# A change to a kernel

A Trainium2 kernel in raw Bass. Each change is traced through the code before it is run; then its result is given, and at the end why.

## The inputs

From the reference program:

~~~python
D_MODEL = 1024
BATCH = 1
SEQ = 1024
DEPTH = 1
DEC_BATCH = 8
DEC_SEQ = 1
PAST_LEN = 8192
PAGE_SIZE = 128
POOL_WIDTH = D_MODEL // 2
POOL_WINDOWS = (2, 4, 8, 16)
N_POOL_GROUPS = len(POOL_WINDOWS)
POOL_GROUP_DIM = POOL_WIDTH // N_POOL_GROUPS
POOL_STATE_LEN = max(POOL_WINDOWS) - 1
N_HEADS = 8
QK_NOPE_DIM = 64
QK_ROPE_DIM = 32
QK_HEAD_DIM = QK_NOPE_DIM + QK_ROPE_DIM
V_HEAD_DIM = 64
MLA_WIDTH = N_HEADS * V_HEAD_DIM
Q_LORA_RANK = 384
KV_LORA_RANK = 256
MIX_WIDTH = POOL_WIDTH + MLA_WIDTH
IN_WIDTH = POOL_WIDTH + Q_LORA_RANK + KV_LORA_RANK + QK_ROPE_DIM
D_FF = 2816
CONV_WIDTH = 3
CONV_STATE_LEN = CONV_WIDTH - 1
ROPE_BASE = 10000.0
RMS_EPS = 1e-6
Q_BLOCK = 128
kernel_name = "hymba_pool_mla_convffn_step"
~~~

The reference program's inputs, by name, type and shape:

~~~text
x_prompt: float32 [1, 1024, 1024]
x_sample: float32 [8, 1, 1024]
cache_ckv: float32 [1, 640, 128, 256]
cache_kpe: float32 [1, 640, 128, 32]
state_pool: float32 [1, 8, 15, 512]
state_conv: float32 [1, 8, 2, 2816]
page_table: int32 [8, 64]
g_mix: float32 [1, 1024]
w_in: float32 [1, 1024, 1184]
g_q_a: float32 [1, 384]
w_uq: float32 [1, 384, 768]
g_qn: float32 [1, 80]
g_kv_a: float32 [1, 256]
w_uk: float32 [1, 256, 8, 64]
g_kn: float32 [1, 80]
w_uv: float32 [1, 256, 8, 64]
w_pool: float32 [1, 4, 128, 128]
s_pool: float32 [1, 512]
g_out: float32 [1, 1024]
w_o: float32 [1, 1024, 1024]
g_ffn: float32 [1, 1024]
w_gate: float32 [1, 1024, 2816]
w_up: float32 [1, 1024, 2816]
conv_w: float32 [1, 3, 2816]
conv_b: float32 [1, 2816]
w_down: float32 [1, 2816, 1024]
~~~

## The kernel

This version passes the check below. Parts that the changes do not touch are left out, as marked.

~~~python
from contextlib import ExitStack
import numpy as np
import concourse.bass as bass
from concourse import mybir
F32 = mybir.dt.float32
F32R = mybir.dt.float32r
I32 = mybir.dt.int32
ALU = mybir.AluOpType
ACT = mybir.ActivationFunctionType
AX = mybir.AxisListType
P = 128
D = 1024
DC = D // P
SEQ = 1024
NB = 8
PAST = 8192
PAGE = 128
TOK = SEQ + NB
NT = SEQ // P + 1
PT = NT - 1
# ... lines 21 to 23 left out
NH, DN, DR, DV = 8, 64, 32, 64
DH = DN + DR
HR = DR // 2
RQ = 384
RK = 256
INW = PW + RQ + RK + DR
MIX = PW + NH * DV
FF = 2816
FC = FF // P
# ... lines 33 to 38 left out
def row_broadcast(ap, n):
    return bass.AP(ap.tensor, ap.offset, [[0, P], [1, n]])
# ... lines 41 to 51 left out
class Ctx:
    def __init__(self, nc, stack, tag):
        self.nc, self.stack, self.tag = nc, stack, tag
    def sb(self, name, shape, dt=F32, side="left"):
        return self.stack.enter_context(self.nc.sbuf_tensor(f"{self.tag}_{name}", shape, dt, side=side))
    def at(self, name, shape, dt, offset):
        return self.nc.alloc_sbuf_tensor_at(f"{self.tag}_{name}", shape, dt, offset=offset)
    def ps(self, name, shape, dt=F32):
        return self.stack.enter_context(self.nc.psum_tensor(f"{self.tag}_{name}", shape, dt))
    def sem(self, name):
        return SEMAPHORES.alloc(self.nc, f"{self.tag}_{name}")
POST = [(0, 1, 0) for _ in range(NT)]
class Steps:
    def __init__(self, eng, sem, base=None):
        self.eng, self.sem, self.n, self.base = eng, sem, 0, base
    def __call__(self, ins):
        self.n += 1
        ins.then_inc(self.sem, 1)
        self.wait(self.n)
    def mark(self, ins):
        self.n += 1
        ins.then_inc(self.sem, 1)
        return self.n
    def wait(self, n):
        self.eng.wait_ge(self.sem, n if self.base is None else self.base + n)
def newton_rsqrt(dve, step, out, mean, guess, tmp):
    step(dve.tensor_tensor(tmp, guess, guess, ALU.mult))
    step(dve.tensor_tensor(tmp, tmp, mean, ALU.mult))
    step(dve.tensor_scalar(tmp, tmp, -0.5, 1.5, ALU.mult, ALU.add))
    return dve.tensor_tensor(out, tmp, guess, ALU.mult)
def project_in(nc, io, keep):
    WB = 4
# ... lines 84 to 89 left out
        w_hi = c.sb("w_hi", [P, DC, INW], F32R)
        w_lo = c.sb("w_lo", [P, DC, INW], F32R)
# ... lines 92 to 115 left out
        w_in = [c.sem(f"w_in{n}") for n in range(WB)]
# ... lines 117 to 124 left out
        act_step, dve_step, pool_step = c.sem("act_step"), c.sem("dve_step"), c.sem("pool_step")
# ... lines 126 to 130 left out
        squared, gl_done = c.sem("squared"), c.sem("gl_done")
# ... lines 132 to 137 left out
        block = stack.enter_context(nc.Block(no_gpsimd_drain=True))
# ... lines 139 to 436 left out
def make_heads(nc, io, keep):
    with ExitStack() as stack:
        c = Ctx(nc, stack, "hd")
        w_uq = c.sb("w_uq", [P, RQ // P, NH * DH])
        w_uk, w_uv = keep.w_uk, keep.w_uv
# ... lines 442 to 451 left out
        ss = c.sb("ss", [P, 2, NH])
# ... lines 453 to 466 left out
        T = c.ps("T", [P, 2, 512])
        consts, w_uq_in = c.sem("consts"), c.sem("w_uq_in")
        projected, units, unit_out = c.sem("projected"), c.sem("units"), c.sem("unit_out")
        squared, summed, guessed = c.sem("squared"), c.sem("summed"), c.sem("guessed")
        q_scaled, k_ready, rotated = c.sem("q_scaled"), c.sem("k_ready"), c.sem("rotated")
        act_step, dve_step, pool_step = c.sem("act_step"), c.sem("dve_step"), c.sem("pool_step")
        gains = c.sem("gains")
        state_turned, state_kept = c.sem("state_turned"), c.sem("state_kept")
        windows, sample_d = c.sem("windows"), c.sem("sample_d")
# ... lines 476 to 482 stand in the diff
        def _(sp):
            col = lambda ap, a, n: ap[0, a:a + n].rearrange("(p o) -> p o", o=1)
            sp.dma_start(w_uq[:], io["w_uq"][0].rearrange("(c p) n -> p c n", p=P)).then_inc(w_uq_in, 16)
            sp.dma_start(state, io["state_pool"][0].rearrange("b r c -> (b r) c")).then_inc(consts, 16)
            sp.dma_start(w_pool[:], io["w_pool"][0].rearrange("g c d -> c g d")).then_inc(consts, 16)
            sp.dma_start(counts[:], io["counts"]).then_inc(consts, 16)
            with nc.allow_non_contiguous_dma(reason="gains as columns, a few hundred values"):
                sp.dma_start(s_pool[:], io["s_pool"][0].rearrange("(g p) -> p g", p=P)).then_inc(consts, 16)
                for j, name in enumerate(("g_qn", "g_kn")):
                    sp.dma_start(g_col[0:DN + HR, j:j + 1], col(io[name], 0, DN + HR)).then_inc(consts, 16)
                    sp.dma_start(g_col[DN + HR:DH, j:j + 1], col(io[name], DN, HR)).then_inc(consts, 16)
            for j, name in enumerate(("g_qn", "g_kn")):
                sp.dma_start(g_row[:, j, 0:DN + HR], row_broadcast(io[name], DN + HR)).then_inc(consts, 16)
# ... lines 496 to 560 left out
        def _(act):
# ... lines 562 to 583 left out
            def keep_units(i, us):
                for u in us:
# ... lines 586 to 590 left out
                    heads = t[0:DH, :].rearrange("p (h t) -> p h t", t=P)
                    hs = slice(4 * ((u - 1) % 2), 4 * ((u - 1) % 2) + 4)
                    cols = slice(i * P, (i + 1) * P) if i < PT else slice(SEQ, TOK)
                    m = P if i < PT else NB
                    if u == 0:
                        nc.scalar.activation(keep.v[:, i, :], t[:, :], ACT.Copy).then_inc(unit_out, 1)
                    elif u < 3:
                        nc.scalar.activation(keep.kT[:, hs, cols], heads[:, :, 0:m], ACT.Copy).then_inc(unit_out, 1)
# ... lines 599 to 606 stand in the diff
                if i >= 1:
# ... lines 608 to 625 left out
        def _(dve):
# ... lines 627 to 677 left out
            dve.wait_ge(units, 5 * PT)
            step(nc.vector.tensor_tensor(keep.q_s[:], q_nat[0:NB, b], g_row[0:NB, 0:1, :].to_broadcast([NB, NH, DH]),
# ... lines 680 to 685 stand in the diff
            pool.wait_ge(consts, 16 * NCONST)
# ... lines 687 to 698 left out
            def window(g):
                src = keep.uT[:, g, :]
                for j in range(g + 1):
# ... lines 702 to 704 left out
                    src = dst
# ... lines 706 to 711 left out
            for i in range(NT):
# ... lines 713 to 718 stand in the diff
        causal = c.sb("causal", [P, P])
# ... lines 720 to 724 left out
        S = c.ps("S", [P, 2, SEQ])
        T = c.ps("T", [P, 2, 512])
        O = c.ps("O", [P, 2, 512])
        mask_in = c.sem("mask_in")
        scored, masked, maxed, exped, normed = (c.sem(n) for n in ("scored", "masked", "maxed", "exped", "normed"))
        inverted = c.sem("inverted")
# ... lines 731 to 736 stand in the diff
        first_unit = [next(u for u, (m, _, _) in enumerate(units) if m == n) for n in range(len(items))] + [len(units)]
        block = stack.enter_context(nc.Block(no_gpsimd_drain=True))
        @block.sync
        def _(sp):
            sp.dma_start(causal[:], io["causal"]).then_inc(mask_in, 16)
            sp.dma_start(keep.mixed_dram[:, 0:4, :], keep.mixT[:, 0:4, :]).then_inc(stored, 16)
            for hp in range(NH // 2):
# ... lines 744 to 749 stand in the diff
# ... lines 750 to 820 left out
        def _(act):
# ... lines 822 to 829 left out
            def keep_p(n):
                if n % 2 == 0 and n >= 4:
                    act.wait_ge(mixed, n // 2 - 1)
                for u in range(first_unit[n], first_unit[n + 1]):
                    act.wait_ge(turned, u + 1)
                    dst, src = keep_unit(u)
                    nc.scalar.activation(dst, src, ACT.Copy).then_inc(kept, 1)
            def keep_out(s):
                hp, i, _ = items[2 * s]
# ... lines 839 to 848 stand in the diff
            keep_out(len(items) // 2 - 1)
CHUNK = P * 8
# ... lines 851 to 875 stand in the diff
        slot_in = keep.slot_in
        near = nc.sbuf_base
        lat = (c.sb("lat0", [P, CHUNKS, 8 * RK]), c.at("lat1", [P, CHUNKS, 8 * RK], F32, nc.sbuf_top))
# ... lines 879 to 901 stand in the diff
        m_hi = (c.at("m0_hi", [P, DC, P], F32R, small), m1_hi)
        w_raw = [c.at(f"w_raw{n}", [P, D // 2], F32, small + 4 * D + 2 * D * n) for n in range(2)]
        assert 8 * D <= 4 * (EXTRA + CELLS)
        cut = [0, RAWS, RAWS + TILES * NH, RAWS + 2 * TILES * NH, CELLS]
        raw, rot, ss = (cells[:, :, cut[n]:cut[n + 1]].rearrange("p a (t h) -> p a t h", h=NH) for n in range(3))
# ... lines 907 to 909 left out
        kpe_sq = c.sb("kpe_sq", [P, 8, DR])
# ... lines 911 to 926 left out
        m_s_lo = c.at("m_s_lo", [P, DC, NB], F32R, squares_at + 8 * DC * NB)
        eps, mix_mean, mix_log, mix_guess, r_mix, x_mean, x_log, x_guess, r_x1, ssx = (
# ... lines 929 to 944 stand in the diff
# ... lines 945 to 949 left out
# ... lines 950 to 961 stand in the diff
        m_in = [c.sem(f"m_in{n}") for n in range(3)]
        x_in = [c.sem(f"x_in{n}") for n in range(XS)]
        stored = [c.sem(f"stored{n}") for n in range(XS)]
# ... lines 965 to 979 left out
        mixed_lo = lambda i: m_s_lo if i == PT else m_lo[i % 3]
        width = lambda i: NB if i == PT else P
# ... lines 982 to 1002 stand in the diff
            sp.wait_ge(probs_done, NB - 1)
            for j in range(2 * DC):
# ... lines 1005 to 1039 left out
        def sequences(eng, body, last=None):
# ... lines 1041 to 1087 left out
        def _(pe):
# ... lines 1089 to 1110 left out
            def keys(par, b, n):
                pe.wait_ge(lo_done, b * PAIRS + n + 1)
                for t in range(2):
                    if n >= 1 or b > 0:
# ... lines 1115 to 1131 stand in the diff
                for g in range(2):
                    last = nc.tensor.matmul(KP[:, (2 + g) * P:(3 + g) * P], kpeT[:, g, :], q_pe[:, par, :],
# ... lines 1134 to 1177 left out
            def project(i, a):
                n = width(i)
                pe.wait_ge(m_lo_done, i + 1)
# ... lines 1181 to 1187 stand in the diff
                        for g in range(2):
# ... lines 1189 to 1237 left out
            for n in range(4):
                for j in range(4):
                    h, ck = divmod(4 * n + j, 2)
                    last = nc.tensor.transpose(W[0:DN, n, j * P:(j + 1) * P], keep.w_uk[:, ck, h * DN:(h + 1) * DN],
                                               keep.ident[:])
# ... lines 1243 to 1255 stand in the diff
            pe.wait_ge(prepared, 1)
            pe.wait_ge(consts, 16)
            sequences(pe, sequence)
            for i in range(NT):
                project(i, 0)
# ... lines 1261 to 1273 left out
        def _(act):
            def sequence(par, b, r):
                later = b > 0
                for n in range(PAIRS):
# ... lines 1278 to 1290 left out
                    elif later:
# ... lines 1292 to 1297 stand in the diff
                        if n == 25:
# ... lines 1299 to 1335 left out
            def hidden_hi(i):
# ... lines 1337 to 1339 left out
                for u in range(2):
                    act.wait_ge(h_turned, 2 * i + u + 1)
                    nc.scalar.activation(keep.h_hi[:, 4 * u:4 * u + 4, i * P:i * P + n],
                                         T[:, u, :].rearrange("p (c t) -> p c t", t=P)[:, :, 0:n],
                                         ACT.Copy).then_inc(h_hi_done, 1)
            def rotary_turned(par, b, n):
                act.wait_ge(pe_turned, b * CHUNKS + n + 1)
                if n >= 1 or b > 0:
                    act.wait_ge(pe_scored, b * CHUNKS + n)
# ... lines 1349 to 1362 stand in the diff
                act.wait_ge(act_step, b + 1 + part)
                nc.scalar.activation(guess[:, a:z], tmp[:, a:z], ACT.Exp, scale=-0.5).then_inc(guessed, 1)
            def exp(par, b):
# ... lines 1366 to 1368 left out
                nc.scalar.activation(probs[:], raw[:, par], ACT.Exp).then_inc(probs_done, 1)
            act.wait_ge(w_turned, 4)
            for ck in range(2):
# ... lines 1372 to 1385 stand in the diff
                split_w_o(j)
                if j == 2 * DC - 2:
# ... lines 1388 to 1393 left out
            for i in range(NT):
# ... lines 1395 to 1399 left out
                if i == FOLD_AT:
                    act.wait_ge(folded, 1)
                    act.wait_ge(sums_read, 1)
                    nc.scalar.activation(ctxT.rearrange("p c h b -> p b c h"), F, ACT.Copy).then_inc(fold_out, 1)
                if i + 2 < NT:
                    square_mixed(i + 2)
                    split_mixed(i + 2)
# ... lines 1407 to 1424 stand in the diff
                    dve.wait_ge(hi_done, b * PAIRS + n + 1)
                    if n >= 2 or later:
                        dve.wait_ge(keyed, b * TILES + 2 * n - 2)
                    nc.vector.tensor_tensor(lo[:, n % 2], TT[:, n % 2, :].rearrange("p (t c k) -> p t c k", t=2, c=2),
# ... lines 1429 to 1436 stand in the diff
                        rotary_scores(par, b, n // 4)
# ... lines 1438 to 1465 left out
            def add(i, a):
                n = width(i)
                xs = x[i % XS][0:n]
                if a == 0:
                    dve.wait_ge(x_in[i % XS], 16 * (i // XS + 1))
# ... lines 1471 to 1478 stand in the diff
                dve.wait_ge(x_guessed, i + 1)
                steps(nc.vector.tensor_scalar(x_mean[0:n], ssx[0:n, i:i + 1], 1.0 / D, EPS, ALU.mult, ALU.add))
# ... lines 1481 to 1499 left out
            def head_norm():
                dve.wait_ge(head_out, 1)
                nc.vector.tensor_tensor(out.rearrange("p (h d) -> p h d", d=DV), O.rearrange("p (h d) -> p h d", d=DV),
                                        inv.unsqueeze(2).to_broadcast([NB, NH, DV]), ALU.mult).then_inc(head_normed, 1)
            def head_keep():
                dve.wait_ge(head_turned, 1)
                nc.vector.tensor_copy(m_s[:, 4:8, :].rearrange("p g b -> p (g b)"), OT).then_inc(head_kept, 1)
# ... lines 1507 to 1516 stand in the diff
                                      KP[:, 2 * P:4 * P].rearrange("p (g k) -> p g k", g=2)[:, :, 0:4 * NH])\
                  .then_inc(pe_out, 1)
                dve.wait_ge(kpe_squared, b * CHUNKS + n + 1)
# ... lines 1520 to 1553 left out
            nc.vector.tensor_tensor(keep.s_new[0:NB], mine, off, ALU.add)
# ... lines 1555 to 1575 stand in the diff
                split_w_o(j)
# ... lines 1577 to 1608 left out
        raw = (keep.gate_raw, c.sb("up_raw", [P, DC, P])[:])
        w_hi = c.sb("w_hi", [P, 2, DC, P], F32R)
        w_lo = c.sb("w_lo", [P, 2, DC, P], F32R)
# ... lines 1612 to 1615 left out
        rows = keep.gT[0:20, FC - 3:FC, :].rearrange("p c t -> p (c t)")[:, 0:FF]
        GU = c.ps("GU", [P, 6, 512])
        T = c.ps("T", [P, FC, 20])
# ... lines 1619 to 1626 left out
        block = stack.enter_context(nc.Block(no_gpsimd_drain=True))
# ... lines 1628 to 1633 left out
        def _(sp):
            def load(kind, f):
                w = io[("w_gate", "w_up")[kind]][0].rearrange("(k p) n -> p k n", p=P)
                sp.dma_start(raw[kind], w[:, :, bass.ds(f * P, P)]).then_inc(raw_in[kind], 16)
            load(1, 0)
            sp.dma_start(rows[0:16, :], io["state_conv"][0].rearrange("b r c -> (b r) c")).then_inc(rows_in, 16)
            sp.dma_start(rows[16:19, :], io["conv_w"][0]).then_inc(rows_in, 16)
            sp.dma_start(rows[19:20, :], io["conv_b"]).then_inc(rows_in, 16)
            for par in range(2):
                sp.dma_start(keep.down_raw[:, par, :], io["w_down"][0, par * P:(par + 1) * P, :])\
                  .then_inc(keep.down_in[par], 16)
            with sp.Fori(1, FC) as f:
                for kind in range(2):
                    sp.wait_ge(lo_done[kind], f)
                    load(kind, f)
        @block.tensor
        def _(pe):
            def chunk(f, first, last):
                for kind in range(2):
                    pe.wait_ge(lo_done[kind], f + 1)
                    if not first:
                        pe.wait_ge((gate_copied, multiplied)[kind], f)
                    for k in range(DC):
                        for n, (w, h) in enumerate(((w_hi, keep.h_hi), (w_hi, keep.h_lo), (w_lo, keep.h_hi))):
                            for j in range(3):
                                ins = nc.tensor.matmul(GU[:, 3 * kind + j, 0:F3], w[:, kind, k, :],
                                                       h[:, k, j * F3:(j + 1) * F3], start=(k == 0 and n == 0),
                                                       stop=(k == DC - 1 and n == 2))
                    ins.then_inc(ready[kind], 1)
                    if first and kind == 0:
                        pe.wait_ge(rows_in, 48)
                        for n in range(FC):
                            ins = nc.tensor.transpose(T[:, n, :], rows[:, n * P:(n + 1) * P], keep.ident[0:20, 0:20])
                        ins.then_inc(turned, 1)
            chunks(pe, chunk)
# ... lines 1669 to 1750 left out
        RING = 6
        CHUNKS_ALL = [(q, f) for q in range(PASSES) for f in range(FC)]
        more = c.sb("raw", [P, RING - 2, D])
        raw = [keep.down_raw[:, 0, :], keep.down_raw[:, 1, :]] + [more[:, n, :] for n in range(RING - 2)]
        w_hi = c.sb("w_hi", [P, 2, D], F32R)
        w_lo = c.sb("w_lo", [P, 2, D], F32R)
# ... lines 1757 to 1760 left out
        OUT = c.ps("OUT", [P, TILE3, 2, 512])
        T = c.ps("T", [P, 2, 512])
        w_in = [*keep.down_in, *(c.sem(f"w_in{n}") for n in range(2, RING))]
# ... lines 1764 to 1774 left out
        block = stack.enter_context(nc.Block(no_gpsimd_drain=True))
# ... lines 1776 to 1782 left out
        def _(sp):
            for m, (q, f) in enumerate(CHUNKS_ALL):
                if m < 2:
                    continue
                if m >= RING:
                    sp.wait_ge(w_lo_done, m - RING + 1)
                    if 0 <= m - RING - DECODE * FC < FC:
                        sp.wait_ge(used_s, m - RING - DECODE * FC + 1)
                sp.dma_start(raw[m % RING], io["w_down"][0, f * P:(f + 1) * P, :]).then_inc(w_in[m % RING], 16)
# ... lines 1792 to 1869 left out
        def _(act):
            def keep_new(us):
                for u in us:
                    a, z = NEW[u]
                    act.wait_ge(new_turned, u + 1)
                    nc.scalar.activation(new_rows[:, a * P:z * P], T[0:2 + NB, u % 2, 0:(z - a) * P], ACT.Copy)\
                      .then_inc(new_kept, 1)
            for m, (q, f) in enumerate(CHUNKS_ALL):
                a, z = RUNS[q]
                b = m % 2
                landed(act, m)
                if m >= 2:
                    act.wait_ge(used, m - 1)
                nc.scalar.activation(w_hi[:, b, :], raw[m % RING], ACT.Copy).then_inc(w_hi_done, 1)
                if m == 0:
                    keep_new((0, 1))
                nc.scalar.activation(g_hi[:, b, 0:(z - a) * P], keep.gT[:, f, a * P:z * P], ACT.Copy).then_inc(g_hi_done, 1)
                if m < 2:
                    keep_new(((2, 3), (4, 5))[m])
# ... lines 1889 to 1922 left out
def program(nc, io):
    with ExitStack() as stack:
        c = Ctx(nc, stack, "keep")
# ... lines 1926 to 1931 stand in the diff
        keep.sub_row = c.sb("sub_row", [P, 1])
        keep.fold = c.sb("fold", [P, NH])
        keep.own = c.sb("own", [NB, NB, NH])
        keep.g_out = c.sb("g_out", [P, DC])
# ... lines 1936 to 1941 stand in the diff
        with ExitStack() as attention:
            c = Ctx(nc, attention, "attn")
            keep.w_uk = c.sb("w_uk", [P, RK // P, NH * DN])
# ... lines 1945 to 1955 stand in the diff
                keep.cos = c.sb("cos", [P, NT, HR])
                keep.sin = c.sb("sin", [P, NT, HR])
                keep.kpe = c.sb("kpe", [P, NT, DR])
# ... lines 1959 to 2029 left out
~~~

## The check

Each version is built for the chip and then run in the instruction-level simulator with its race detector on. The run must end, and the outputs must be finite and agree with the reference within bounds. A version can fail by a data race, a semaphore race, a deadlock, NaN or inf, wrong values, a read of memory that it has not written, or a refusal by the build. The simulator fills memory that was never written with NaN and refuses most reads of bytes that still belong to an earlier tile.

## Change 1, to the kernel above

~~~diff
--- before.py
+++ after.py
@@ -476,7 +476,7 @@
         y_made, y_kept = c.sem("y_made"), c.sem("y_kept")
         NCONST = 10
         UNITS = ([(i, u) for i in range(PT) for u in range(5)] + [("y", g, j) for g in range(4) for j in range(2)]
-                 + [(PT, 3), (PT, 4)] + [("y", g, 2) for g in range(4)])
+                 + [("y", g, 2) for g in range(4)])
         number = {unit: n for n, unit in enumerate(UNITS)}
         block = stack.enter_context(nc.Block(no_gpsimd_drain=True))
         @block.sync
@@ -599,8 +599,7 @@
                     else:
                         if i == 0 and u == 3:
                             act.wait_ge(gains, 1)
-                        dst = keep.qT[:, hs, cols] if i < PT else keep.q_new[:, hs, :]
-                        nc.scalar.activation(dst, heads[:, :, 0:m], ACT.Copy,
+                        nc.scalar.activation(keep.qT[:, hs, cols], heads[:, :, 0:m], ACT.Copy,
                                              scale=gqk_col[:]).then_inc(unit_out, 1)
             for i in range(NT):
                 squares(i)
@@ -680,6 +679,17 @@
                                          ALU.mult))
             step(nc.vector.tensor_tensor(prod, keep.q_s[:], k_nat[0:NB, b], ALU.mult))
             step(nc.vector.tensor_reduce(keep.s_own[:], prod, AX.X, ALU.add))
+            q = keep.q_s[:, :, 0:DN]
+            big, none, ge = (keep.mirror[:, n, :] for n in (BIG, NONE, SIGN))
+            step(nc.vector.tensor_reduce(big, q, AX.X, ALU.max, apply_absolute_value=True))
+            step(nc.vector.tensor_scalar(none, big, 1e-30, None, ALU.is_lt))
+            step(nc.vector.tensor_tensor(ge, big, none, ALU.add))
+            step(nc.vector.reciprocal(ge, ge))
+            step(nc.vector.tensor_tensor(keep.v_row, q, ge.unsqueeze(2).to_broadcast([NB, NH, DN]), ALU.mult))
+            step(nc.vector.tensor_tensor(keep.v_row[:, :, 0], keep.v_row[:, :, 0], none, ALU.add))
+            step(nc.vector.tensor_scalar(ge, keep.v_row[:, :, 0], 0.0, None, ALU.is_ge))
+            step(nc.vector.tensor_tensor(keep.w_row, keep.v_row, keep.v_row, ALU.mult))
+            step(nc.vector.tensor_reduce(keep.mirror[:, SQUARE, :], keep.w_row, AX.X, ALU.add))
         @block.gpsimd
         def _(pool):
             step = Steps(pool, pool_step)
@@ -713,6 +723,7 @@
                 rotate(i)
                 if i % 2 == 0 and i // 2 < 4:
                     window(i // 2)
+BIG, NONE, SIGN, SQUARE, LOG, GUESS, NORM, ARM, STEP, BETA, COEF = range(11)
 def attend_prompt(nc, io, keep):
     with ExitStack() as stack:
         c = Ctx(nc, stack, "at")
@@ -731,6 +742,10 @@
         turned, kept = c.sem("turned"), c.sem("kept")
         mixed, out_kept = c.sem("mixed"), c.sem("out_kept")
         stored = c.sem("stored")
+        mirror_step, norm_guessed, arm_made, arm_guessed, mirror_made = (
+            c.sem("mirror_step"), c.sem("norm_guessed"), c.sem("arm_made"), c.sem("arm_guessed"), c.sem("mirror_made"))
+        row_stored, mirror_logged = c.sem("row_stored"), c.sem("mirror_logged")
+        stat = [keep.mirror[:, n, :] for n in range(COEF + 1)]
         items = [(hp, i if hp % 2 == 0 else PT - 1 - i, e) for hp in range(NH // 2) for i in range(PT)
                  for e in range(2)]
         units = [(n, a, min(4, i + 1 - a)) for n, (hp, i, e) in enumerate(items) for a in range(0, i + 1, 4)]
@@ -744,6 +759,31 @@
                 sp.wait_ge(out_kept, PT * (hp + 1))
                 sp.dma_start(keep.mixed_dram[:, 4 + hp, 0:SEQ], keep.mixT[:, 4 + hp, 0:SEQ]).then_inc(stored, 16)
             sp.wait_ge(stored, 16 * (1 + NH // 2))
+        @block.gpsimd
+        def _(pool):
+            step = Steps(pool, mirror_step)
+            first = keep.v_row[:, :, 0]
+            pool.wait_ge(norm_guessed, 1)
+            step(newton_rsqrt(nc.gpsimd, step, stat[STEP], stat[SQUARE], stat[GUESS], stat[LOG]))
+            step(nc.gpsimd.tensor_tensor(stat[NORM], stat[SQUARE], stat[STEP], ALU.mult))
+            step(nc.gpsimd.tensor_scalar(stat[SIGN], stat[SIGN], 2.0, -1.0, ALU.mult, ALU.add))
+            step(nc.gpsimd.tensor_tensor(stat[ARM], stat[SIGN], first, ALU.mult))
+            step(nc.gpsimd.tensor_tensor(stat[ARM], stat[ARM], stat[NORM], ALU.add))
+            step(nc.gpsimd.tensor_tensor(stat[STEP], stat[SIGN], stat[NORM], ALU.mult))
+            step(nc.gpsimd.tensor_tensor(first, first, stat[STEP], ALU.add))
+            step(nc.gpsimd.tensor_tensor(stat[COEF], stat[STEP], stat[BIG], ALU.mult))
+            step(nc.gpsimd.tensor_scalar(stat[COEF], stat[COEF], -1.0, None, ALU.mult))
+            nc.gpsimd.tensor_tensor(stat[ARM], stat[ARM], stat[NORM], ALU.mult).then_inc(arm_made, 1)
+            pool.wait_ge(arm_guessed, 1)
+            step(nc.gpsimd.tensor_tensor(stat[STEP], stat[ARM], stat[GUESS], ALU.mult))
+            step(nc.gpsimd.tensor_scalar(stat[STEP], stat[STEP], 1.0, -2.0, ALU.mult, ALU.add))
+            step(nc.gpsimd.tensor_tensor(stat[BETA], stat[STEP], stat[GUESS], ALU.mult))
+            nc.gpsimd.tensor_tensor(keep.w_row, keep.v_row, stat[BETA].unsqueeze(2).to_broadcast([NB, NH, DN]), ALU.mult)\
+              .then_inc(mirror_made, 1)
+            pool.wait_ge(mirror_made, 1)
+            pool.dma_start(keep.w_dram.rearrange("b (h d) -> b h d", h=NH), keep.w_row).then_inc(row_stored, 16)
+            pool.dma_start(keep.coef_dram, stat[COEF]).then_inc(row_stored, 16)
+            pool.wait_ge(row_stored, 32)
         @block.tensor
         def _(pe):
             def score(n):
@@ -839,10 +879,23 @@
                 act.wait_ge(mixed, s + 1)
                 nc.scalar.activation(keep.mixT[:, 4 + hp, i * P:(i + 1) * P], O[:, s % 2, 0:P], ACT.Copy)\
                   .then_inc(out_kept, 1)
+            def guess_norm():
+                nc.scalar.activation(stat[LOG], stat[SQUARE], ACT.Ln).then_inc(mirror_logged, 1)
+                act.wait_ge(mirror_logged, 1)
+                nc.scalar.activation(stat[GUESS], stat[LOG], ACT.Exp, scale=-0.5).then_inc(norm_guessed, 1)
+            def guess_inverse():
+                act.wait_ge(arm_made, 1)
+                nc.scalar.activation(stat[LOG], stat[ARM], ACT.Ln).then_inc(mirror_logged, 1)
+                act.wait_ge(mirror_logged, 2)
+                nc.scalar.activation(stat[GUESS], stat[LOG], ACT.Exp, scale=-1.0).then_inc(arm_guessed, 1)
             exp(0)
             for n in range(len(items)):
                 if n + 1 < len(items):
                     exp(n + 1)
+                if n == 14:
+                    guess_norm()
+                if n == 30:
+                    guess_inverse()
                 keep_p(n)
                 if n % 2 == 1 and n >= 3:
                     keep_out(n // 2 - 1)
@@ -851,25 +904,26 @@
 CHUNKS = PAST // CHUNK
 TILES = PAST // P
 PAIRS = TILES // 2
-HALF = NH // 2 * DN + NH // 2
-WIDE = HALF + NH // 2
-KEYS = (slice(NH // 2, HALF), slice(0, NH // 2 * DN))
-SCORES = (slice(0, NH // 2), slice(NH // 2 * DN, HALF))
+WIDE = NH * DN
+RING = CHUNKS * 3 // 2
 RAWS = (TILES + 1) * NH
 CELLS = RAWS + 2 * TILES * NH + TILES
 EXTRA = 2 * D - CELLS
 XS = 3
 HALF_AT = tuple(n for n in range(19, PAIRS) if n != 28)
+FRESH_AT, HI_AT, LO_AT = (20, 22), (23, 25), (24, 27)
 FOLD_AT, HEADS_AT, TURN_AT = 3, 4, 5
 TOP_AT, PEAK_AT, SPREAD_AT, TOTAL_AT, CTX_AT = 9, 11, 13, 17, 21
 def gather(nc, io, keep, kpe, lat, b):
     par = b % 2
     for n in range(CHUNKS):
         s = par * CHUNKS + n
+        if b >= 1 and n >= RING - CHUNKS:
+            nc.gpsimd.wait_ge(keep.kpe_squared, (b - 1) * CHUNKS + n - (RING - CHUNKS) + 1)
         at = bass.IndirectOffsetOnAxis(ap=keep.index[:, b * CHUNKS + n:b * CHUNKS + n + 1], axis=0)
-        for dst, name in ((kpe[par], "cache_kpe"), (lat[par], "cache_ckv")):
+        for dst, name in ((kpe[:, (b * CHUNKS + n) % RING, :], "cache_kpe"), (lat[par][:, n, :], "cache_ckv")):
             rows = io[name][0].rearrange("n (s k) c -> (n s) (k c)", k=8)
-            nc.gpsimd.indirect_dma_start(dst[:, n, :], None, rows, at).then_inc(keep.slot_in[s], 16)
+            nc.gpsimd.indirect_dma_start(dst, None, rows, at).then_inc(keep.slot_in[s], 16)
 def cache_and_merge(nc, io, keep):
     with ExitStack() as stack:
         c = Ctx(nc, stack, "ca")
@@ -879,23 +933,25 @@
         w_o_hi = c.at("w_o_hi", [P, DC, D], F32R, near)
         w_o_lo = c.at("w_o_lo", [P, DC, D], F32R, near + 4 * DC * D)
         early = nc.sbuf_base
-        kpe0 = c.sb("kpe0", [P, CHUNKS, 8 * DR])
-        m0 = c.at("m0", [P, DC, P], F32, early)
-        m0_lo = c.at("m0_lo", [P, DC, P], F32R, early)
-        msq = c.at("msq", [P, 2, 4, P], F32, early + 4 * D)
+        kpe = c.sb("kpe", [P, RING, 8 * DR])
+        m1 = c.at("m1", [P, DC, P], F32, early)
+        m1_lo = c.at("m1_lo", [P, DC, P], F32R, early)
+        m0 = c.at("m0", [P, DC, P], F32, early + 4 * D)
+        m0_lo = c.at("m0_lo", [P, DC, P], F32R, early + 4 * D)
+        msq = c.at("msq", [P, 2, 4, P], F32, early + 8 * D)
         after = nc.sbuf_base
-        kpe = (kpe0, c.sb("kpe1", [P, CHUNKS, 8 * DR]))
         w_hi = c.sb("w_hi", [P, 2, 2, WIDE], F32R)
+        lo_at = nc.sbuf_base
         w_lo = c.sb("w_lo", [P, 2, 2, WIDE], F32R)
+        fresh = c.at("fresh", [P, 2, 2, WIDE], F32, lo_at)
         hi = c.sb("hi", [P, 2, 2, 2, P], F32R)
         lo = c.sb("lo", [P, 2, 2, 2, P], F32R)
-        sq = c.sb("sq", [P, 2, 2, 4 * DN])
-        m = (m0, *(c.at(f"m{n}", [P, DC, P], F32, after + 4 * D * (n - 1)) for n in (1, 2)))
-        m_lo = (m0_lo, *(c.at(f"m{n}_lo", [P, DC, P], F32R, after + 4 * D * (n - 1)) for n in (1, 2)))
-        m1_hi = c.at("m1_hi", [P, DC, P], F32R, after + 8 * D)
-        x = [c.at(f"x{n}", [P, D], F32, after + (12 + 4 * n) * D) for n in range(XS)]
-        h2 = c.at("h2", [P, D], F32, after + (12 + 4 * XS) * D)
-        assert after + (16 + 4 * XS) * D <= nc.sbuf_base
+        m = (m0, m1, c.at("m2", [P, DC, P], F32, after))
+        m_lo = (m0_lo, m1_lo, c.at("m2_lo", [P, DC, P], F32R, after))
+        m1_hi = c.at("m1_hi", [P, DC, P], F32R, after + 4 * D)
+        x = [c.at(f"x{n}", [P, D], F32, after + (8 + 4 * n) * D) for n in range(XS)]
+        h2 = c.at("h2", [P, D], F32, after + (8 + 4 * XS) * D)
+        assert after + (12 + 4 * XS) * D <= nc.sbuf_base
         small = nc.sbuf_base
         c.sb("extra", [P, EXTRA])
         cells = c.sb("cells", [P, 2, CELLS])
@@ -929,16 +985,17 @@
             spare[:, 3 * DC * NB + n:3 * DC * NB + z] for n, z in ((0, 1), (1, 3), (3, 5), (5, 7), (7, 11), (11, 12),
                                                                  (12, 13), (13, 14), (14, 15), (15, 15 + NT)))
         r_mix = r_mix.rearrange("p (b a) -> p b a", b=2)
-        KK = c.ps("KK", [P, 2, 2, 512])
+        KS = c.ps("KS", [P, 4, 512])
+        KK, SQ = KS[:, 0:2, :], KS[:, 2:4, :]
         TT = c.ps("TT", [P, 2, 512])
         KP = c.ps("KP", [P, 512])
         CT = c.ps("CT", [P, 512])
         topT, spread = CT[0:NH, RK:RK + P], CT[:, RK + P:RK + P + NH]
-        OUT, T = KK, TT
+        OUT, T = KS[:].rearrange("p (g a) n -> p a g n", a=2), TT
         SS = KP[:, 0:2 * P].rearrange("p (a n) -> p a n", a=2)
         F = CT[:, NB * NH:NB * NH + P].rearrange("p (b c h) -> p b c h", b=NB, c=2)
         L, OT, O = CT[:, 0:NB * NH], CT[:, 0:4 * NB], CT[0:NB, :]
-        w_set, q_set, cleared = c.sem("w_set"), c.sem("q_set"), c.sem("cleared")
+        q_set, cleared = c.sem("q_set"), c.sem("cleared")
         turned, hi_done, lo_done = c.sem("turned"), c.sem("hi_done"), c.sem("lo_done")
         keyed, squared, summed, scored = c.sem("keyed"), c.sem("squared"), c.sem("summed"), c.sem("scored")
         pe_turned, pe_kept, pe_scored, pe_out = (c.sem("pe_turned"), c.sem("pe_kept"), c.sem("pe_scored"),
@@ -950,12 +1007,13 @@
         top_turned, peaked, diag_set, top_spread = (c.sem("top_turned"), c.sem("peaked"), c.sem("diag_set"),
                                                     c.sem("top_spread"))
         complete, pool_step = c.sem("complete"), c.sem("pool_step")
-        act_step, kpe_squared, pe_summed = (c.sem("act_step"), c.sem("kpe_squared"),
-                                                      c.sem("pe_summed"))
+        act_step, pe_summed = c.sem("act_step"), c.sem("pe_summed")
+        kpe_squared = keep.kpe_squared = c.sem("kpe_squared")
         consts, zeroed = c.sem("consts"), c.sem("zeroed")
         w_turned, w_kept = c.sem("w_turned"), c.sem("w_kept")
-        absorbed, qa_hi_done, rep_done, rep_turned = (c.sem(n) for n in ("absorbed", "qa_hi_done", "rep_done",
-                                                                        "rep_turned"))
+        absorbed, absorbed_kept, rep_done, rep_turned, mirrors_kept = (
+            c.sem(n) for n in ("absorbed", "absorbed_kept", "rep_done", "rep_turned", "mirrors_kept"))
+        w_in, coef_in, w_made, w_hi_set, w_step = (c.sem(n) for n in ("w_in", "coef_in", "w_made", "w_hi_set", "w_step"))
         prepared, dve_step = c.sem("prepared"), c.sem("dve_step")
         w_o_in = [c.sem(f"w_o_in{n}") for n in range(2)]
         w_o_hi_done, w_o_lo_done = c.sem("w_o_hi_done"), c.sem("w_o_lo_done")
@@ -982,21 +1040,31 @@
         flat = cells[:].rearrange("p a n -> p (a n)")
         w_ukT = [flat[0:DN, n * NH * P:(n + 1) * NH * P].rearrange("p (h k) -> p h k", h=NH) for n in range(2)]
         rep = flat[0:NB, 2 * NH * P:3 * NH * P].rearrange("p (h s d) -> p h s d", h=NH, s=4)
+        mirrorT = flat[0:DN, 3 * NH * P:3 * NH * P + NH * NB].rearrange("p (h b) -> p h b", h=NH)
+        w_row = keep.w_uv[:, 1, :]
         mine, off = (mean[0:NB].rearrange("p t h -> p (t h)")[:, n * NB * NH:(n + 1) * NB * NH]
                      .rearrange("p (b h) -> p b h", h=NH) for n in range(2))
-        W = KK[:].rearrange("p t a n -> p (t a) n")
+        W = KS
         A = TT[:, 0, 0:2 * NH * NB].rearrange("p (c h b) -> p c h b", c=2, h=NH)
         B = TT[:, 1, 0:NH * NB].rearrange("p (h b) -> p h b", h=NH)
+        V = TT[:, 0, 2 * NH * NB:3 * NH * NB].rearrange("p (h b) -> p h b", h=NH)
         block = stack.enter_context(nc.Block(no_gpsimd_drain=True))
         @block.sync
         def _(sp):
             sp.wait_ge(zeroed, 1)
             sp.dma_start(keep.ckv_s[0:NB, :], io["new_ckv_sample"][0, :, 0, :]).then_inc(consts, 16)
+            sp.dma_start(keep.coef[:].rearrange("p b h -> p (b h)"), row_broadcast(keep.coef_dram, NB * NH)).then_inc(coef_in, 16)
             def load_m(i):
                 sp.dma_start(m[i % 3][:], keep.mixed_dram[:, :, i * P:(i + 1) * P]).then_inc(m_in[i % 3], 16)
             def load_x(i):
                 sp.dma_start(x[i % XS][:], x_rows[i]).then_inc(x_in[i % XS], 16)
-            sp.wait_ge(prepared, 1)
+            for b in range(NB):
+                if b >= 1:
+                    sp.wait_ge(w_made, 2 * b)
+                if b >= 2:
+                    sp.wait_ge(complete, b - 1)
+                sp.dma_start(w_row, row_broadcast(keep.w_dram[b:b + 1, :], WIDE)).then_inc(w_in, 16)
+            sp.wait_ge(w_made, 2 * NB)
             sp.dma_start(g_ffn, row_broadcast(io["g_ffn"], D)).then_inc(g_ffn_in, 16)
             sp.wait_ge(pe_summed, (NB - 1) * CHUNKS)
             load_m(0)
@@ -1115,17 +1183,15 @@
                         pe.wait_ge(scored, b * TILES + 2 * n + t - 1)
                     terms = [(x, w, ck) for ck in range(2) for x, w in ((hi, w_hi), (hi, w_lo), (lo, w_hi))]
                     for m, (x, w, ck) in enumerate(terms):
-                        for half in range(2):
-                            last = nc.tensor.matmul(KK[:, t, half, 0:HALF], x[:, n % 2, t, ck, :],
-                                                    w[:, ck, half, par * (NH // 2):par * (NH // 2) + HALF],
-                                                    start=(m == 0), stop=(m == 5))
+                        last = nc.tensor.matmul(KK[:, t, :], x[:, n % 2, t, ck, :], w[:, par, ck, :],
+                                                start=(m == 0), stop=(m == 5))
                     last.then_inc(keyed, 1)
             def turn_rotary(par, b, n):
                 if n >= 1 or b > 0:
                     pe.wait_ge(pe_out, b * CHUNKS + n)
                 for g in range(2):
-                    last = nc.tensor.transpose(KP[:, g * P:(g + 1) * P], kpe[par][:, n, g * P:(g + 1) * P],
-                                               keep.ident[:])
+                    last = nc.tensor.transpose(KP[:, g * P:(g + 1) * P],
+                                               kpe[:, (b * CHUNKS + n) % RING, g * P:(g + 1) * P], keep.ident[:])
                 last.then_inc(pe_turned, 1)
             def rotary(par, b, n):
                 pe.wait_ge(pe_kept, b * CHUNKS + n + 1)
@@ -1181,7 +1247,6 @@
                 if i >= 1:
                     pe.wait_ge(x1_half, 2 * i - 1 + a)
                 else:
-                    pe.wait_ge(squared, NB * TILES - 1 + a)
                     pe.wait_ge(scored, NB * TILES - 1 + a)
                 for k in range(4 * a, 4 * a + 4):
                     for q, (h, w) in enumerate(((mixed_hi(i), w_o_hi), (mixed_hi(i), w_o_lo), (mixed_lo(i), w_o_hi))):
@@ -1243,13 +1308,15 @@
                 last.then_inc(w_turned, 1)
             pe.wait_ge(rep_done, 1)
             for h in range(NH):
+                nc.tensor.transpose(V[0:DN, h, :], keep.v_row[:, h, :], keep.ident[0:NB, 0:NB])
                 last = nc.tensor.transpose(B[:, h, :], rep[:, h].rearrange("b s d -> b (s d)"),
                                            keep.ident[0:NB, 0:NB])
             last.then_inc(rep_turned, 1)
             pe.wait_ge(w_kept, 2)
+            pe.wait_ge(mirrors_kept, 1)
             for ck in range(2):
                 for h in range(NH):
-                    last = nc.tensor.matmul(A[:, ck, h, :], w_ukT[ck][:, h, :], keep.q_new[0:DN, h, :],
+                    last = nc.tensor.matmul(A[:, ck, h, :], w_ukT[ck][:, h, :], mirrorT[:, h, :],
                                             start=True, stop=True)
             last.then_inc(absorbed, 1)
             pe.wait_ge(cleared, 1)
@@ -1292,6 +1359,8 @@
                         squares(1 - par, b - 1, PAIRS - 1)
                     if n % 4 == 0:
                         rotary_turned(par, b, n // 4)
+                    if b < NB - 1 and n in HI_AT:
+                        split_w(b + 1, HI_AT.index(n))
                     if b == NB - 1:
                         if n in HALF_AT:
                             split_w_o(HALF_AT.index(n))
@@ -1349,14 +1418,17 @@
                 nc.scalar.activation(kpeT[:].rearrange("p g k -> p (g k)"), KP[:, 0:2 * P], ACT.Copy).then_inc(pe_kept, 1)
                 if n >= 1 or b > 0:
                     act.wait_ge(pe_summed, b * CHUNKS + n)
-                nc.scalar.activation(kpe_sq[:].rearrange("p k d -> p (k d)"), kpe[par][:, n, :], ACT.Square)\
+                nc.scalar.activation(kpe_sq[:].rearrange("p k d -> p (k d)"), kpe[:, (b * CHUNKS + n) % RING, :], ACT.Square)\
                   .then_inc(kpe_squared, 1)
             def squares(par, b, n):
                 for t in range(2):
                     act.wait_ge(keyed, b * TILES + 2 * n + t + 1)
                     if n >= 1 or b > 0:
                         act.wait_ge(summed, b * TILES + 2 * n + t - 1)
-                    nc.scalar.activation(sq[:, t], KK[:, t, :, KEYS[par]], ACT.Square).then_inc(squared, 1)
+                    nc.scalar.activation(SQ[:, t, :], KK[:, t, :], ACT.Square).then_inc(squared, 1)
+            def split_w(b, ck):
+                act.wait_ge(w_made, 2 * b + ck + 1)
+                nc.scalar.activation(w_hi[:, b % 2, ck, :], fresh[:, b % 2, ck, :], ACT.Copy).then_inc(w_hi_set, 1)
             def guess_norms(b, part=0, a=0, z=TILES):
                 act.wait_ge(averaged, b + 1 + part)
                 nc.scalar.activation(tmp[:, a:z], mean[:, a:z], ACT.Ln).then_inc(act_step, 1)
@@ -1372,14 +1444,12 @@
                 nc.scalar.activation(w_ukT[ck].rearrange("p (n a) k -> p n a k", a=2),
                                      W[0:DN].rearrange("p n (a c k) -> p n a c k", a=2, c=2)[:, :, :, ck, :],
                                      ACT.Copy).then_inc(w_kept, 1)
+            act.wait_ge(rep_turned, 1)
+            nc.scalar.activation(mirrorT, V[0:DN], ACT.Copy).then_inc(mirrors_kept, 1)
+            act.wait_ge(absorbed, 1)
+            nc.scalar.activation(keep.u[:], A.rearrange("p c h b -> p c b h"), ACT.Copy).then_inc(absorbed_kept, 1)
             for ck in range(2):
-                last = nc.scalar.activation(w_hi[:, ck, :, NH // 2:HALF], keep.w_uk[:, ck, :].rearrange("p (a n) -> p a n", a=2),
-                                            ACT.Copy)
-            last.then_inc(w_set, 1)
-            act.wait_ge(absorbed, 1)
-            for ck in range(2):
-                last = nc.scalar.activation(keep.qa_hi[:, ck, :, :], A[:, ck].rearrange("p h b -> p b h"), ACT.Copy)
-            last.then_inc(qa_hi_done, 1)
+                split_w(0, ck)
             sequences(act, sequence)
             squares(1, NB - 1, PAIRS - 1)
             for j in range(len(HALF_AT), 2 * DC):
@@ -1407,18 +1477,29 @@
                 hidden_hi(i)
         @block.vector
         def _(dve):
+            def refresh(b, ck):
+                if ck == 0:
+                    dve.wait_ge(w_in, 16 * (b + 1))
+                    if b > 1:
+                        dve.wait_ge(keyed, b * TILES - TILES)
+                new = fresh[:, b % 2, ck, :].rearrange("p (h d) -> p h d", h=NH)
+                made = nc.vector.tensor_tensor(new, w_row.rearrange("p (h d) -> p h d", h=NH),
+                                               keep.u[:, ck, b, :].unsqueeze(2).to_broadcast([P, NH, DN]), ALU.mult)
+                made.then_inc(w_step, 1)
+                dve.wait_ge(w_step, 2 * b + ck + 1)
+                nc.vector.tensor_tensor(fresh[:, b % 2, ck, :], fresh[:, b % 2, ck, :], keep.w_uk[:, ck, :], ALU.add)\
+                  .then_inc(w_made, 1)
+            def refresh_lo(b, ck):
+                dve.wait_ge(w_hi_set, 2 * b + ck + 1)
+                last = nc.vector.tensor_tensor(w_lo[:, b % 2, ck, :], fresh[:, b % 2, ck, :],
+                                               w_hi[:, b % 2, ck, :].bitcast(F32), ALU.subtract)
+                if ck == 1:
+                    last.then_inc(q_set, 1)
             def queries(par, b):
                 if b > 1:
-                    dve.wait_ge(keyed, b * TILES - TILES)
                     dve.wait_ge(pe_scored, b * CHUNKS - CHUNKS)
-                for dst, src in ((w_hi, keep.qa_hi), (w_lo, keep.qa_lo)):
-                    for ck in range(2):
-                        nc.vector.tensor_scalar(dst[:, ck, :, par * HALF:par * HALF + NH // 2],
-                                                src[:, ck, bass.ds(b, 1), :].bitcast(F32)
-                                                .rearrange("p o (a h) -> p (o a) h", a=2), 1.0, None, ALU.mult)
                 nc.vector.tensor_scalar(q_pe[:, par, 0:4 * NH], keep.q_pe[:, bass.ds(b, 1)].rearrange("p o s h -> p (o s h)"),
-                                        1.0, None, ALU.mult)\
-                  .then_inc(q_set, 1)
+                                        1.0, None, ALU.mult)
             def sequence(par, b, r):
                 later = b > 0
                 for n in range(PAIRS):
@@ -1429,8 +1510,12 @@
                                             hi[:, n % 2].bitcast(F32), ALU.subtract).then_inc(lo_done, 1)
                     if n == 0 and later:
                         sums(1 - par, b - 1, PAIRS - 1)
-                    if n == 24 and b < NB - 1:
+                    if n in FRESH_AT and b < NB - 1:
+                        refresh(b + 1, FRESH_AT.index(n))
+                    if n == LO_AT[0] and b < NB - 1:
                         queries(1 - par, b + 1)
+                    if n in LO_AT and b < NB - 1:
+                        refresh_lo(b + 1, LO_AT.index(n))
                     if n >= 1:
                         sums(par, b, n - 1)
                     if n % 4 == 3:
@@ -1471,8 +1556,8 @@
                 else:
                     dve.wait_ge(x1_half, 2 * i + 1)
                 dve.wait_ge(half_done, 2 * i + a + 1)
-                nc.vector.scalar_tensor_tensor(out=xs, in0=OUT[0:n, a].rearrange("p g n -> p (g n)"),
-                                               scalar=r_mix[0:n, i % 2, a:a + 1], in1=xs,
+                xs = xs.rearrange("p (g n) -> p g n", g=2)
+                nc.vector.scalar_tensor_tensor(out=xs, in0=OUT[0:n, a], scalar=r_mix[0:n, i % 2, a:a + 1], in1=xs,
                                                op0=ALU.mult, op1=ALU.add).then_inc(x1_half, 1)
             def norm_x1(i):
                 n = width(i)
@@ -1507,10 +1592,10 @@
             def sums(par, b, n, tiles=(0, 1)):
                 for t in tiles:
                     dve.wait_ge(squared, b * TILES + 2 * n + t + 1)
-                    nc.vector.tensor_reduce(ss[:, par, 2 * n + t, :], sq[:, t].rearrange("p a (h d) -> p (a h) d", d=DN),
+                    nc.vector.tensor_reduce(ss[:, par, 2 * n + t, :], SQ[:, t, :].rearrange("p (h d) -> p h d", d=DN),
                                             AX.X, ALU.add).then_inc(summed, 1)
-                    nc.vector.tensor_copy(raw[:, par, 2 * n + t, :].rearrange("p (a h) -> p a h", a=2),
-                                          KK[:, t, :, SCORES[par]]).then_inc(scored, 1)
+                    nc.vector.tensor_tensor(raw[:, par, 2 * n + t, :], KK[:, t, :].rearrange("p (h d) -> p h d", d=DN)[:, :, 0],
+                                            keep.coef[:, b, :], ALU.mult).then_inc(scored, 1)
             def rotary_scores(par, b, n):
                 dve.wait_ge(pe_scored, b * CHUNKS + n + 1)
                 nc.vector.tensor_copy(rot[:, par, 8 * n:8 * n + 8, :].rearrange("p (g s) h -> p g (s h)", g=2),
@@ -1555,21 +1640,19 @@
             nc.vector.memset(CT[:], 0.0)
             nc.vector.memset(q_pe[:], 0.0).then_inc(cleared, 1)
             dve.wait_ge(cleared, 1)
-            dve.wait_ge(w_set, 1)
-            for ck in range(2):
-                nc.vector.tensor_tensor(w_lo[:, ck, :, NH // 2:HALF], keep.w_uk[:, ck, :].rearrange("p (a n) -> p a n", a=2),
-                                        w_hi[:, ck, :, NH // 2:HALF].bitcast(F32), ALU.subtract)
             dve.wait_ge(rep_turned, 1)
             for s in range(4):
                 rows = slice(DR * s, DR * (s + 1))
                 last = nc.vector.tensor_copy(keep.q_pe[rows, :, s, :], B[rows].rearrange("p h b -> p b h"))
-            dve.wait_ge(qa_hi_done, 1)
-            for ck in range(2):
-                last = nc.vector.tensor_tensor(keep.qa_lo[:, ck, :, :], A[:, ck].rearrange("p h b -> p b h"),
-                                               keep.qa_hi[:, ck, :, :].bitcast(F32), ALU.subtract)
             last.then_inc(prepared, 1)
             dve.wait_ge(prepared, 1)
             queries(0, 0)
+            dve.wait_ge(coef_in, 16)
+            dve.wait_ge(absorbed_kept, 1)
+            for ck in range(2):
+                refresh(0, ck)
+            for ck in range(2):
+                refresh_lo(0, ck)
             sequences(dve, sequence)
             sums(1, NB - 1, PAIRS - 1)
             for j in range(len(HALF_AT), 2 * DC):
@@ -1926,6 +2009,8 @@
         keep = Keep()
         SEMAPHORES.taken = []
         keep.mixed_dram = nc.dram_tensor("mixed_scratch", (P, MIX // P, TOK), F32, kind="Internal").ap()
+        keep.w_dram = nc.dram_tensor("mirror_scratch", (NB, NH * DN), F32, kind="Internal").ap()
+        keep.coef_dram = nc.dram_tensor("coef_scratch", (NB, NH), F32, kind="Internal").ap()
         keep.x_dram = nc.dram_tensor("x_scratch", (NT, P, D), F32, kind="Internal").ap()
         keep.ident = c.sb("ident", [P, P])
         keep.ones = c.sb("ones", [P, P])
@@ -1936,6 +2021,10 @@
         keep.total = c.sb("total", [P, NB, NH])
         keep.ctx = c.sb("ctx", [P, NB, RK])
         keep.q_s = keep.ctx[0:NB].rearrange("p b c -> p (b c)")[:, NH * DH:2 * NH * DH].rearrange("p (h d) -> p h d", h=NH)
+        rows = keep.ctx[0:NB].rearrange("p b c -> p (b c)")
+        keep.v_row = rows[:, 0:NH * DN].rearrange("p (h d) -> p h d", h=NH)
+        keep.mirror = rows[:, NH * DN:NH * DN + 11 * NH].rearrange("p (n h) -> p n h", h=NH)
+        keep.w_row = rows[:, 2 * NH * DH:2 * NH * DH + NH * DN].rearrange("p (h d) -> p h d", h=NH)
         keep.w_uv = c.sb("w_uv", [P, RK // P, NH * DV])
         keep.gate_raw = keep.w_uv[:].rearrange("p c (a n) -> p (c a) n", n=P)
         keep.down_raw = keep.ctx[:].rearrange("p (t a) c -> p t (a c)", t=2)
@@ -1945,11 +2034,10 @@
             keep.s_own = c.sb("s_own", [NB, NH])
             keep.pages = c.sb("pages", [P, PAST // CHUNK * NB], I32)
             keep.index = c.sb("index", [P, PAST // CHUNK * NB], I32)
-            keep.q_new = c.sb("q_new", [DH, NH, NB])
             keep.s_new = c.sb("s_new", [P, NB, NH])
             keep.q_pe = c.sb("q_pe", [P, NB, 4, NH])
-            keep.qa_hi = c.sb("qa_hi", [P, 2, NB, NH], F32R)
-            keep.qa_lo = c.sb("qa_lo", [P, 2, NB, NH], F32R)
+            keep.u = c.sb("u", [P, 2, NB, NH])
+            keep.coef = c.sb("coef", [P, NB, NH])
             keep.ckv_s = c.sb("ckv_s", [P, RK])
             with ExitStack() as late:
                 c = Ctx(nc, late, "late")
~~~

### Trace

1. The hunks, in order.
- `UNITS` loses `(PT, 3), (PT, 4)`; `keep_units` no longer writes `q_new`.
- `make_heads` DVE: nine steps write `keep.mirror`, `v_row`, `w_row`, all inside `keep.ctx`.
- `attend_prompt`: seven new semaphores, a GpSimd block, two DMAs to `w_dram` and `coef_dram`, `guess_norm` and `guess_inverse` on ACT.
- `WIDE` becomes 512, `RING` = 12; `gather` writes `kpe` as a ring behind `kpe_squared`.
- SBUF: `m1`, `m0`, `msq` over `kpe`; `fresh` over `w_lo`; `sq` removed; `x`, `h2` moved.
- PSUM: `KS` four banks, `KK` banks 0-1, `SQ` banks 2-3, `OUT` a permuted view; `V` in `TT` bank 0.
- `w_row = keep.w_uv[:, 1, :]`, reloaded per sequence by SP under `w_in`.
- PE: `keys` with N = 512; the wait on `squared` leaves `project`; `V` transposes; `A` reads `mirrorT`.
- ACT: `split_w`, `squares` into `SQ`, `keep.u`. DVE: `refresh`, `refresh_lo`, new `sums`, `add`; waits on `w_set`, `qa_hi_done` go.
- `program`: new DRAM scratch, `u`, `coef`.

2. `ctx` columns. `v_row` 0:512, `mirror` 512:600, `q_s` 768:1536, `w_row` 1536:2048; the row has 8·256 = 2048. No overlap among the four. The definition of `prod` is left out. Each of the nine DVE instructions goes through `step`, which waits for completion.

3. Does dropping two units strand a wait? `dve.wait_ge(units, 5 * PT)` needs 40, and the first 40 units stand. The PE and ACT loops that walk `UNITS` are left out.

4. Mirror block. `guess_norm` writes LOG, waits `mirror_logged` 1, writes GUESS, raises `norm_guessed`. Pool uses LOG as scratch only after that wait. `guess_inverse` rewrites LOG and GUESS after `arm_made`, which follows stepped Pool reads of both. n = 14 and 30 lie within 64 items. The stores follow `pool.wait_ge(mirror_made, 1)` and `row_stored` 32 is awaited before the block ends, so both DRAM buffers are written before `cache_and_merge` reads them.

5. Values. With v = q/big, u = v + sign·norm·e0, ARM = norm·(norm + |v0|), so H = I − u·uᵀ/ARM. STEP = ARM·g − 2 and BETA = STEP·g ≈ −1/ARM, one Newton step. `fresh` = W + (W·u)·(BETA·u) = W·H, which keeps key norms. Column 0 of k·H equals −k·v/(sign·norm), and COEF = −sign·norm·big gives k·q. The algebra agrees.

6. Ring. For b = 1, n = 0..3 go to slots 8..11, never used before. n = 4 goes to slot 0 and waits `kpe_squared` ≥ 1; ACT raises it after `act.wait_ge(pe_turned, ...)`, so both readers of slot 0 are done. For b = 2, n = 0 goes to slot 4, last filled at global chunk 4; the earlier Pool wait at b = 1, n = 7 is only for 4, and 5 is needed. The caller's waits before `gather` are left out; in the passing code they had to free `kpe[par]` of b − 2, and chunk 4 belongs to b = 0.

7. Aliases over `kpe`. b = 7 holds chunks 56..63, slots 8..11 then 0..3. Each slot is 1 KiB: `m1` covers slots 0-3, `m0` 4-7, `msq` 8-11. `load_m(0)` waits `pe_summed` 56, freeing slots 4-7 (chunks 52..55). `msq` now lies over b = 7's first four chunks, where before it lay over `kpe0`; the wait ahead of its first write is left out. The assert: 12288 + 12288 = 24576 bytes against 8192 + 8192 + 4096 + 4096 = 24576. It holds with equality.

8. `w_in` counting. SP issues load b after `w_made` ≥ 2b, so one load is in flight. `refresh(b, 0)` waits 16(b+1). `w_made` reaches 2b on the second add of b − 1, after `w_step` confirms the last read of `w_row`. `w_step` counts 1, 2 for b = 0 and 15, 16 for b = 7, matching `2 * b + ck + 1`. The wait on `complete` b − 1 suggests another tenant of `w_uv`; those lines are left out.

9. Is `w_hi[:, b % 2]` overwritten while PE reads it? `split_w` waits `w_made`, which follows `dve.wait_ge(keyed, b * TILES - TILES)`: for b = 2 that is 64, all of sequence 0. `refresh_lo` rewrites `fresh` in place after `w_hi_set`, so ACT has finished reading. No cycle appears: ACT n = 23 needs DVE n = 20, DVE n = 24 needs ACT n = 23. `q_set` still rises once per sequence, now on a later DVE instruction than the `q_pe` write.

10. PSUM in the main loop. Six matmuls form one group in one bank. ACT reads `KK[:, t]` and writes `SQ[:, t]`; DVE touches both only after `squared`; ACT rewrites `SQ` after `summed`; PE rewrites `KK` after `scored`, which lies behind `squared`. That chain also replaces the removed wait in `project`. For `project(0, 0)`, `OUT[:, 0]` is banks 0 and 2; `scored` 511 is the instruction after the DVE reduce of bank 2, on the same in-order queue. The multiply has one PSUM input.

11. Prologue, `TT` bank 0. `V` is columns 128:192, `A` 0:128. PE writes `V`; ACT reads it after `rep_turned`; PE writes `A` after `mirrors_kept`; ACT reads `A` after `absorbed`. DVE reads `B` in bank 1. No two engines share a bank at once. `mirrorT` is flat 3072:3136, past `rep`.

12. What did the removed waits carry? Before, `prepared` followed `dve.wait_ge(qa_hi_done, 1)`, so PE's `pe.wait_ge(prepared, 1)` meant ACT had finished reading `A`. Now `prepared` rises after the four `B` copies, which need only `rep_turned`. PE issues the `A` matmuls, passes `cleared`, `prepared`, `consts`, and enters `sequences`. `TT[:, n % 2, :]` holds the turned latents, so trip n = 0 of b = 0 rewrites bank 0. ACT reads `A` at `nc.scalar.activation(keep.u[:], A...)`, and only DVE waits on `absorbed_kept`.

13. Can another wait cover it? `q_set` does follow `absorbed_kept`. Whether PE waits on `q_set` before the first transposes or only before `keys` is left out. On the printed lines the PE's entry gate no longer orders its next write of `TT` bank 0 after ACT's read, and the gate that did so was taken out by this diff. The Trainium skill, "PSUM — Partial Sum Buffer", states that a PE write and an ACT read of one bank and quadrant collide even on different columns.

14. Weighing. Counts, values and shapes close. The build risks are the `fresh`/`w_lo` alias of two dtypes and twelve more semaphores, neither shown to fail. The weakest place is step 12: ACT's read of `A` against PE's first rewrite of `TT` bank 0, an ordering lost with `qa_hi_done`, met at the start of `cache_and_merge`. The `msq` move comes later and is only possible. The forecast is a data race on `TT` bank 0; a pass remains plausible if `q_set` gates that write.

Verdict before the run: it fails with a data race (chance of passing: 42 in 100).

### Result

The version failed with a data race.

~~~text
PsumBankConflict: PSUM bank conflict (core 0): Activation READ(ca_TT) and the earlier PE WRITE(ca_TT) both use PSUM bank 4, partitions 0-31, and nothing orders them: the earlier instruction is PE instruction #1757 and engine Activation is only synchronized with PE instructions through #1753.
Prior Instruction I-5891 :  PE Matmult out=[dt.float32@ca_TT_set+384:[[1024, 128], [1, 128]]] in=[dt.float32@keep_ident_set:[[128, 128], [1, 128]], dt.float32@ca_lat0_set+384:[[16384, 128], [1, 128]]] start_tensor_calc=True stop_tensor_calc=True is_transpose=True tile_size=(128, 128) tile_position=(0, 0)  update:S[ca_turned]++1
Current Instruction I-12700 : ACT Activation wait:S[ca_absorbed]>=1 out=[dt.float32@attn_u_set:[[128, 128], [1, 128]]] in=[dt.float32@ca_TT_set:[[1024, 128], [64, 2], [1, 8], [8, 8]], 0, 1, 0] func=ActivationFunctionType.Copy  update:S[ca_absorbed_kept]++1
~~~

## Trying a fix

Step 12 found it: PE instruction #1757, the `lat0` transpose into `ca_TT` bank 4, precedes ACT's read of `A`, while ACT knows PE only through #1753. PE lacks a wait on `absorbed_kept` at its entry gate, the one place ahead of every sequence transpose.

~~~diff
--- before.py
+++ after.py
@@ -1322,4 +1322,5 @@
             pe.wait_ge(cleared, 1)
             pe.wait_ge(prepared, 1)
+            pe.wait_ge(absorbed_kept, 1)
             pe.wait_ge(consts, 16)
             sequences(pe, sequence)
~~~

ACT raises `absorbed_kept` when its copy of `A` completes, so PE's first sequence transpose now follows that read. No cycle arises: the copy needs only `absorbed`, which PE raises beforehand. The count is 1, raised once. The remaining risk is a second fault that this early stop hid, in the left-out waits over `msq`, the moved `x` tiles, or the reuse of `w_uv` as `w_row`. A pass is more likely than not. Chance of passing: 73 in 100.

The patched version passed the check.

The run confirms the ordering in the simulator; the patched version was not run on a chip. It cures the fault and keeps all of change 1. "the one place" is false: DVE could wait before raising `prepared`. "needs only `absorbed`" is false: `rep_turned` and `w_turned` stand before it. The run reports nothing at the left-out waits; no hunk was tested alone.

## Why change 1 failed

The Trainium skill, "PSUM — Partial Sum Buffer", gives the rule: order engines by bank and quadrant, so disjoint columns still collide. Before the change, `dve.wait_ge(qa_hi_done, 1)` ahead of `prepared` protected ACT's read. The outputs on a chip could be wrong (not run): overlapping accesses raise a collision error and mostly give the reader wrong data. By the `(t c k)` layout, an earlier transpose likely overwrites `A` itself.

The trace in hindsight. Step 12 decided it. Step 11's "No two engines share a bank at once" is false: ACT's read of `A` and PE's transposes share `TT` bank 0. Step 12's "need only `rep_turned`" is false: the copies also follow `dve.wait_ge(cleared, 1)`. Step 13 rested on left-out lines; the message settles that `q_set` does not gate those transposes. Steps 3, 6, 7 and 8 also rested on left-out lines. The patched version keeps the `msq` move, the ring, the `fresh` alias and the net twelve added semaphores; it builds and passes the simulator.

To carry over. When a change removes a wait that stood before a semaphore increment, list every engine that waits on that semaphore and what the removed wait ordered for it. For a PSUM bank and quadrant reused by PE, check that PE's next write follows the completion of the last ACT or DVE access there.
